# Hybrid gated linear attention layer with cross-attention and 32-expert top-4 MoE

A Trainium2 kernel in raw Bass, and a series of changes to it. Each change is traced through the code, then its result is given.

The kernel runs one layer over 256 tokens: gated linear-attention heads, cross-attention, and a mixture of 32 experts with four chosen per token. Every engine has its own instruction stream, and semaphores with explicit counts order the reads and writes of different engines. The expert part loops over the 32 experts and, inside each, over blocks of 64 rows. For a block the vector engine writes the selection matrix `sel`, the tensor engine gathers the rows into `bank_a`, and the expert's weight chunks, brought in once per expert, feed the gate, up and down products. The work is pipelined by one block: while block n is computed, the tensor engine transposes the previous block's `yT_sb` and `selg`, the scalar engine copies them to `yb` and `combT`, and `scatter` adds them into the four `bank_y` banks.

## The inputs

The reference program's inputs, by name, type and shape:

~~~text
x: float32 [1, 256, 1024]
mem: float32 [1, 256, 1024]
norm_mix_w: float32 [1, 1024]
w_in: float32 [1, 1024, 3600]
hg_lb_logits: float32 [2, 512]
hg_onorm_w: float32 [1, 128]
gla_w_gk2: float32 [1, 16, 256]
gla_b_gk: float32 [1, 256]
gla_onorm_w: float32 [1, 128]
w_out: float32 [1, 1024, 1024]
norm_xa_w: float32 [1, 1024]
norm_mem_w: float32 [1, 1024]
w_xq: float32 [1, 1024, 1024]
w_xkv: float32 [1, 1024, 2048]
w_xo: float32 [1, 1024, 1024]
norm_moe_w: float32 [1, 1024]
w_router: float32 [1, 1024, 32]
b_router: float32 [1, 32]
w_gate_up: float32 [1, 32, 1024, 2048]
b_gate_up: float32 [1, 32, 2048]
w_down: float32 [1, 32, 1024, 1024]
b_down: float32 [1, 32, 1024]
norm_final_w: float32 [1024]
~~~

## The kernel

This version passes the check below. Parts that the changes do not touch are left out, as marked.

~~~python
from contextlib import ExitStack
from types import SimpleNamespace
import numpy as np
import concourse.bass as bass
from concourse import mybir
F32 = mybir.dt.float32
I32 = mybir.dt.int32
U32 = mybir.dt.uint32
ALU = mybir.AluOpType
ACT = mybir.ActivationFunctionType
AX = mybir.AxisListType
P = 128
D = 1024
T = 256
NT = T // P
KT = D // P
EPS = 1e-6
CHUNK = 64
VD = 128
HEADS = 4
QT = 6
GKD = 64
RANK = 16
GATE_NORM = 16.0
C_HQ, C_HF, C_HI, C_HG, C_GQ, C_GV, C_GG, C_GLR = 0, 512, 1024, 1536, 2048, 2560, 3072, 3584
XH = 4
E = 32
TOPK = 4
LIMIT = 7.0
ALPHA = 1.702
ROWS = 64
MAXB = T // ROWS
CHUNKS = 12
GU_CHUNKS = KT
PW = 512
SLOTS = 6
PANELS = [("w_in", C_HF, "hf1"), ("w_in", C_HQ, "hq1"), ("w_in", C_GQ, "gk"), ("w_in", C_HI, "hi1"),
# ... lines 38 to 40 left out
LEVELS = [1, 2, 4, 8, 16, 32, 64, 128]
def four(name):
    return [f"{name}{t}{h}" for t in range(2) for h in range(2)]
def level_jobs(s):
    return [f"lv{s}_h{t}" for t in range(NT if s < P else 1)] + [f"lv{s}_g{half}" for half in range(2)]
JOBS = (four("xT") + ["hf0", "hf1", "glr", "z"] + four("mT") + ["hq0", "hq1", "fT0", "fT1", "b0", "b1", "b2", "gq", "gk"]
# ... lines 47 to 52 left out
SEMS = """x_in w_mix_in mem_in vec_in lb_in glr_in gk_bias_in router_in moe_row_in final_row_in bias_in
 consts_ready masks_ready s_zeroed x_squared x_normed mem_squared mem_normed lb_diff lb_exp f_ready lnf_ready
 z_abs z_exp z_ln g_ready hq_exp k_ready r_diff r_exp r_ready gate_exp gate_ready y_ready x1_squared x1_normed
 neg_max p_exp p_ready x2_squared h2_ready gate_max gate_exps chosen_ready nb_ready gates_ready up_gated mean_ready root_ln root_guess
 dve_step pool_step swiglu_step sel_ready xb_psum xb_ready yb0_psum yb0_ready comb_psum
 comb_ready yb1_psum yb1_ready gate_done g_clamped sig_ready act_ready selg_ready chunk_used yT_ready
 scattered out_summed out_squared out_ready stored""".split()
def build(nc, A, out):
    ctx = ExitStack()
    with ctx:
        ctx.enter_context(nc.allow_non_contiguous_dma("small vectors are laid out by feature"))
        def sb(name, cols, dt=F32, rows=P):
            return ctx.enter_context(nc.sbuf_tensor(name, [rows, cols], dt))
        sem = SimpleNamespace(**{n: ctx.enter_context(nc.semaphore(n)) for n in SEMS})
        bank_full = [ctx.enter_context(nc.semaphore(f"bank_full{b}")) for b in range(8)]
        bank_taken = [ctx.enter_context(nc.semaphore(f"bank_taken{b}")) for b in range(8)]
        panel_in = [ctx.enter_context(nc.semaphore(f"panel_in{s}")) for s in range(SLOTS)]
        chunk_in = [ctx.enter_context(nc.semaphore(f"chunk_in{k}")) for k in range(CHUNKS)]
        banks = [ctx.enter_context(nc.psum_tensor(f"bank{b}", [P, 512], F32)) for b in range(8)]
# ... lines 72 to 80 left out
        r_t = sb("r_levels", 2 * QT * T)
        s_t = sb("s_matrices", 2 * HEADS * 3 * P)
        tmp_t = sb("tmp", 1024)
        row_t = sb("rows", 1024)
# ... lines 85 to 94 left out
        def fm(t, off=0):
            return t[:, off:off + KT * T].rearrange("p (k t) -> p k t", t=T)
        def tm(t, off=0, n=D):
            return t[:, off:off + NT * n].rearrange("p (t n) -> p t n", n=n)
        small = region1
        x_res = tm(x_res_t)
# ... lines 101 to 120 left out
        sel = region7[:, 0:128].rearrange("p (t r) -> p t r", t=NT)[:, :, 0:ROWS]
        selg = region7[:, 128:256].rearrange("p (t r) -> p t r", t=NT)[:, :, 0:ROWS]
        xbT = region7[:, 256:256 + KT * ROWS].rearrange("p (k r) -> p k r", r=ROWS)
        combT = region7[0:ROWS, 768:768 + T]
        act_t, g_t, u_t, sg_t, yT_sb = (region7[:, c:c + KT * ROWS].rearrange("p (k r) -> p k r", r=ROWS)
                                        for c in range(1024, 3584, 512))
        yb = region7[0:ROWS, 3584:3584 + D]
# ... lines 128 to 131 left out
        R = r_t[:, :].rearrange("p (a k t) -> p a k t", a=2, t=T)
        o_tok = r_t[:, 0:NT * D].rearrange("p (t n) -> p t n", n=D)
        S = s_t[:, :].rearrange("p (h a i) -> p h a i", h=2 * HEADS, a=3)
        def S_gla(half):
            return S[:, HEADS + half::2, :, :]
        g_tok = tm(s_t, 0, 768)
        e_f = tm(s_t, 1536, 512)
# ... lines 139 to 159 left out
        def panel(n):
            s = n % SLOTS
            return ring[:, s * 4096:(s + 1) * 4096].rearrange("p (k n) -> p k n", n=PW)
        def chunk(k):
            return ring[:, k * 2048:(k + 1) * 2048]
        def bank_of(job):
            return banks[JOBS.index(job) % 8]
        def wait_full(eng, job):
            n = JOBS.index(job)
            eng.wait_ge(bank_full[n % 8], n // 8 + 1)
        def wait_taken(eng, job):
            n = JOBS.index(job)
            eng.wait_ge(bank_taken[n % 8], n // 8 + 1)
        def taken(ins, job):
            ins.then_inc(bank_taken[JOBS.index(job) % 8], 1)
        bank_y = [[banks[0], banks[1]], [banks[2], banks[3]]]
        bank_a, bank_g, bank_u, bank_d = banks[4], banks[5], banks[6], banks[7]
# ... lines 177 to 189 left out
            def load_chunk(e, k):
                if k < GU_CHUNKS:
                    src = A.w_gate_up[0, e, k * P:(k + 1) * P, :]
                    dst = chunk(k)
                else:
                    j = k - GU_CHUNKS
                    src = A.w_down[0, e, 2 * j * P:(2 * j + 2) * P, :].rearrange("(a p) n -> p a n", p=P)
                    dst = chunk(k).rearrange("p (a n) -> p a n", a=2)
                sp.dma_start(dst, src).then_inc(chunk_in[k], 16)
# ... lines 199 to 213 left out
        def _(pool):
            def by_feature(v):
                return v.rearrange("(k p) -> p k", p=P)
            pool.dma_start(w_mix, by_feature(A.norm_mix_w[0])).then_inc(sem.w_mix_in, 16)
            pool.dma_start(w_glr, A.w_in[0, :, C_GLR:C_GLR + RANK].rearrange("(k p) n -> p k n", p=P)).then_inc(sem.glr_in, 16)
# ... lines 219 to 221 left out
            steps = [0]
            def link(ins):
                steps[0] += 1
                ins.then_inc(sem.pool_step, 1)
                pool.wait_ge(sem.pool_step, steps[0])
            link(pool.memset(ident[:, :], 0.0))
# ... lines 228 to 265 left out
        def _(pe):
            done = [0]
            def begin(job):
                n = done[0]
                assert JOBS[n] == job, (JOBS[n], job)
                if n >= 8:
                    wait_taken(pe, JOBS[n - 8])
                return banks[n % 8]
            def end(ins):
                ins.then_inc(bank_full[done[0] % 8], 1)
                done[0] += 1
            def arrived(first_job_weight, c0):
                n = [p[:2] for p in PANELS].index((first_job_weight, c0))
                pe.wait_ge(panel_in[n % SLOTS], 16 * (n // SLOTS + 1))
                return panel(n)
            def transposes(prefix, src):
                for t in range(NT):
                    for h in range(2):
                        bk = begin(f"{prefix}{t}{h}")
                        for i in range(4):
                            k = 4 * h + i
                            last = pe.transpose(bk[:, i * P:(i + 1) * P], src[:, t, k * P:(k + 1) * P], ident[:, :])
                        end(last)
            def by_feature(job, w, m, rhs):
                bk = begin(job)
                for i in range(2):
                    for k in range(KT):
                        last = pe.matmul(bk[:, i * T:(i + 1) * T], w[:, k, (m + i) * P:(m + i + 1) * P], rhs[:, k, :],
                                         start=(k == 0), stop=(k == KT - 1))
                end(last)
            def by_token(job, w, t, lhs):
                bk = begin(job)
                for k in range(KT):
                    last = pe.matmul(bk[:, :], lhs[:, k, t * P:(t + 1) * P], w[:, k, :], start=(k == 0), stop=(k == KT - 1))
                end(last)
            def level(n):
                pe.wait_ge(sem.r_ready, n + 1)
                s = LEVELS[n]
                tiles = [(t, t) for t in range(NT)] if s < P else [(0, 1)]
                def scores(out_, rows, j, i):
                    return pe.matmul(out_, rows[:, j * P:(j + 1) * P], rows[:, i * P:(i + 1) * P], start=True, stop=True)
                for j, i in tiles:
                    bk = begin(f"lv{s}_h{j}")
                    for h in range(HEADS):
                        last = scores(bk[:, h * P:(h + 1) * P], R[:, n % 2, h, :], j, i)
                    end(last)
                for half in range(2):
                    bk = begin(f"lv{s}_g{half}")
                    for h in range(2):
                        rows = R[GKD * half:GKD * (half + 1), n % 2, HEADS + h, :]
                        for a, (j, i) in enumerate(tiles):
                            c = (h * len(tiles) + a) * P
                            last = scores(bk[:, c:c + P], rows, j, i)
                    end(last)
            pe.wait_ge(sem.consts_ready, 1)
            pe.wait_ge(sem.x_normed, NT)
            transposes("xT", xn)
# ... lines 323 to 381 left out
            for k in range(QT):
                for t in range(NT):
                    if k < HEADS:
                        c, n, rhs = t * 2 * HEADS + k, 1, ones[:, 0:1]
                    else:
                        c, n, rhs = t * 2 * HEADS + HEADS + 2 * (k - HEADS), 2, tri[:, CHUNK - 1::CHUNK]
                    last = pe.matmul(bk[:, c:c + n], R[:, 0, k, t * P:(t + 1) * P], rhs, start=True, stop=True)
            end(last)
            for job in level_jobs(64) + level_jobs(128) + ["hi0", "hi1", "gv0", "gv1"]:
                wait_taken(pe, job)
            for t in range(NT):
                for g, group in enumerate("hg"):
                    bk = begin(f"o{t}{group}")
                    for h in range(HEADS):
                        hh = g * HEADS + h
                        parts = [(0, 0)] if t == 0 else [(2, 0), (1, 1)]
                        for a, j in parts:
# ... lines 399 to 477 left out
            end(last)
            pe.wait_ge(sem.chosen_ready, 1)
            bk = begin("rank")
            pe.matmul(bk[:, 0:E], strict[:, :], chosen[:, 0, :], start=True, stop=True)
# ... lines 482 to 500 left out
                              start=True, stop=False, skip_group_check=True)
            def transposed(out_, in_, mode=True):
                return pe.matmul(out_, in_, ident[:, :], start=True, stop=True, is_transpose=mode, skip_group_check=True)
            def rows_of_block(h, bk, mode=True):
                for i in range(4):
                    last = transposed(bk[0:ROWS, i * P:(i + 1) * P], yT_sb[:, 4 * h + i, :], mode)
                return last
            def gates_of_block(bk, mode=True):
                for t in range(NT):
                    last = transposed(bk[0:ROWS, t * P:(t + 1) * P], selg[:, t, :], mode)
                return last
            def scatter(h):
                for t in range(NT):
                    last = pe.matmul(bank_y[t][h][:, :], combT[:, t * P:(t + 1) * P], yb[:, h * 512:(h + 1) * 512],
                                     start=False, stop=False, skip_group_check=True)
                return last
            with pe.Fori(0, E) as e:
                blocks = pe.value_load(table[0:1, bass.ds(e, 1)], min_val=1, max_val=MAXB)
                first = pe.value_load(table[0:1, bass.ds(e + E, 1)], min_val=0, max_val=MAXB * E)
                in_e = pe.snap(16 * e + 16)
                with pe.Fori(0, blocks) as c:
                    w0 = pe.snap(first + c)
                    w1 = pe.snap(first + c + 1)
                    pe.wait_ge(sem.sel_ready, w1)
                    for k in range(KT):
                        if k == KT // 2:
                            pe.wait_ge(sem.yT_ready, w0)
                        for t in range(NT):
                            last = pe.matmul(bank_a[:, k * ROWS:(k + 1) * ROWS], h2[:, t, k * P:(k + 1) * P], sel[:, t, :],
                                             start=(t == 0), stop=(t == NT - 1), skip_group_check=True)
                    last.then_inc(sem.xb_psum, 1)
                    rows_of_block(0, bank_d).then_inc(sem.yb0_psum, 1)
                    pe.wait_ge(sem.xb_ready, w1)
                    for k in range(GU_CHUNKS):
                        pe.wait_ge(chunk_in[k], in_e)
                        if k == 3:
                            pe.wait_ge(sem.selg_ready, w0)
                            pe.wait_ge(sem.yb0_ready, w1)
                        wk = chunk(k)
                        for m in range(16):
                            bk, i = (bank_g, m) if m < 8 else (bank_u, m - 8)
                            last = pe.matmul(bk[:, i * ROWS:(i + 1) * ROWS], wk[:, m * P:(m + 1) * P], xbT[:, k, :],
                                             start=(k == 0 and i == 0), stop=(k == KT - 1), skip_group_check=True)
                            if k == KT - 1 and m == 7:
                                last.then_inc(sem.gate_done, 1)
                        last.then_inc(sem.chunk_used, 1)
                        if k == 3:
                            gates_of_block(bank_d).then_inc(sem.comb_psum, 1)
                    rows_of_block(1, bank_a).then_inc(sem.yb1_psum, 1)
                    pe.wait_ge(sem.comb_ready, w1)
                    scatter(0)
                    pe.wait_ge(sem.yb1_ready, w1)
                    scatter(1)
                    pe.wait_ge(sem.act_ready, w1)
                    for j in range(CHUNKS - GU_CHUNKS):
                        pe.wait_ge(chunk_in[GU_CHUNKS + j], in_e)
                        wj = chunk(GU_CHUNKS + j)
                        for a in range(2):
                            f = 2 * j + a
                            for m in range(KT):
                                last = pe.matmul(bank_d[:, m * ROWS:(m + 1) * ROWS], wj[:, a * D + m * P:a * D + (m + 1) * P],
                                                 act_t[:, f, :], start=(f == 0 and m == 0), stop=(f == KT - 1), skip_group_check=True)
                        last.then_inc(sem.chunk_used, 1)
            total = pe.value_load(table[0:1, 3 * E:3 * E + 1], min_val=E, max_val=MAXB * E)
            total1 = pe.snap(total + 1)
            pe.wait_ge(sem.yT_ready, total)
            rows_of_block(0, bank_a, False)
            rows_of_block(1, bank_g, False).then_inc(sem.yb1_psum, 1)
            pe.wait_ge(sem.selg_ready, total)
            gates_of_block(bank_d, False).then_inc(sem.comb_psum, 1)
            pe.wait_ge(sem.yb1_ready, total1)
            pe.wait_ge(sem.comb_ready, total1)
            scatter(0)
            scatter(1).then_inc(sem.scattered, 1)
        @block.scalar
        def _(act):
            def fn(out_, in_, func, **kw):
                return nc.scalar.activation(out_, in_, func, **kw)
            def rows_squared(src, i, t, signal):
                fn(squares, src[:, t, :], ACT.Square, accum_out=ssq[:, i + t:i + t + 1]).then_inc(signal, 1)
                act.wait_ge(signal, t + 1)
            roots = [0]
            def root_guess(dst, mean):
                roots[0] += 1
                act.wait_ge(sem.mean_ready, roots[0])
                fn(dst, mean, ACT.Ln).then_inc(sem.root_ln, 1)
                act.wait_ge(sem.root_ln, roots[0])
                fn(dst, dst, ACT.Exp, scale=-0.5).then_inc(sem.root_guess, 1)
            def row_norm(i, t):
                root_guess(rstd[:, i + t:i + t + 1], ssq[:, i + t:i + t + 1])
            def take(job, dst, src=None, **kw):
                wait_full(act, job)
                src = bank_of(job)[:, :] if src is None else src
                taken(fn(dst, src, ACT.Copy, **kw), job)
            def tiles(job, n):
                return bank_of(job)[:, :].rearrange("p (k t) -> p k t", t=n)
            for t in range(NT):
                act.wait_ge(sem.x_in, 32)
# ... lines 599 to 622 left out
            for i in range(3):
                take(f"b{i}", bT[:, 2 * i:2 * i + 2, :], tiles(f"b{i}", T), scale=1.0 if i < 2 else 1.0 / GATE_NORM)
            take("gq", qT[:, 4:6, :], tiles("gq", T), scale=GKD ** -0.5)
            take("gk", kT[:, 4:6, :], tiles("gk", T))
            def decay(n):
                act.wait_ge(sem.r_diff, n + 1)
                fn(R[:, n % 2], R[:, n % 2], ACT.Exp).then_inc(sem.r_exp, 1)
            def gate_exp(name, i):
                for t in range(NT):
                    if i == 0:
                        wait_taken(act, f"hq{t}")
                    else:
                        act.wait_ge(sem.gate_ready, t + 1)
                    wait_full(act, f"{name}{t}")
                    fn(tmp[:, t, :], bank_of(f"{name}{t}")[:, :], ACT.Exp, scale=-1.0).then_inc(sem.gate_exp, 1)
# ... lines 638 to 656 left out
            for t in range(NT):
                take(f"xv0{t}", xv0[:, t, :])
            take("lv128_h0", S[:, 0:HEADS, 2, :], tiles("lv128_h0", P))
            for half in range(2):
                take(f"lv128_g{half}", S_gla(half)[:, :, 2, :], tiles(f"lv128_g{half}", P)[:, 0:2, :])
# ... lines 662 to 677 left out
            for t in range(NT):
                for h in range(2):
                    job = f"sc{t}{h}"
                    act.wait_ge(sem.neg_max, 2 * t + h + 1)
                    for i in range(2):
                        a = 2 * h + i
                        ins = fn(probs[:, t, a, :], bank_of(job)[:, i * T:(i + 1) * T], ACT.Exp,
                                 bias=nmax[:, t, a:a + 1], accum_out=psums[:, t, a:a + 1])
                    taken(ins, job)
            for h in range(XH):
                take(f"pT{h}", probsT[:, h], tiles(f"pT{h}", T))
# ... lines 689 to 705 left out
            with act.Fori(0, E) as e:
                blocks = act.value_load(table[0:1, bass.ds(e, 1)], min_val=1, max_val=MAXB)
                first = act.value_load(table[0:1, bass.ds(e + E, 1)], min_val=0, max_val=MAXB * E)
                with act.Fori(0, blocks) as c:
                    w1 = act.snap(first + c + 1)
                    act.wait_ge(sem.xb_psum, w1)
                    fn(xbT, bank_a[:, :].rearrange("p (k r) -> p k r", r=ROWS), ACT.Copy).then_inc(sem.xb_ready, 1)
                    act.wait_ge(sem.yb0_psum, w1)
                    fn(yb[:, 0:512], bank_d[0:ROWS, :], ACT.Copy).then_inc(sem.yb0_ready, 1)
                    act.wait_ge(sem.comb_psum, w1)
                    fn(combT, bank_d[0:ROWS, 0:T], ACT.Copy).then_inc(sem.comb_ready, 1)
                    act.wait_ge(sem.yb1_psum, w1)
                    fn(yb[:, 512:1024], bank_a[0:ROWS, :], ACT.Copy).then_inc(sem.yb1_ready, 1)
                    act.wait_ge(sem.g_clamped, w1)
                    fn(sg_t, g_t, ACT.Sigmoid, scale=ALPHA).then_inc(sem.sig_ready, 1)
                    act.wait_ge(sem.chunk_used, act.snap(CHUNKS * w1))
                    fn(yT_sb, bank_d[:, :].rearrange("p (k r) -> p k r", r=ROWS), ACT.Copy).then_inc(sem.yT_ready, 1)
            total1 = act.snap(act.value_load(table[0:1, 3 * E:3 * E + 1], min_val=E, max_val=MAXB * E) + 1)
            act.wait_ge(sem.yb1_psum, total1)
            fn(yb[:, 0:512], bank_a[0:ROWS, :], ACT.Copy).then_inc(sem.yb0_ready, 1)
            fn(yb[:, 512:1024], bank_g[0:ROWS, :], ACT.Copy).then_inc(sem.yb1_ready, 1)
            act.wait_ge(sem.comb_psum, total1)
            fn(combT, bank_d[0:ROWS, 0:T], ACT.Copy).then_inc(sem.comb_ready, 1)
            for t in range(NT):
# ... lines 730 to 734 left out
        def _(dve):
            v = nc.vector
            steps = [0]
            def link(ins):
                steps[0] += 1
                ins.then_inc(sem.dve_step, 1)
                dve.wait_ge(sem.dve_step, steps[0])
            def tiles(job, n):
                return bank_of(job)[:, :].rearrange("p (k t) -> p k t", t=n)
            roots = [0]
            def inv_rms(dst, src, n):
                roots[0] += 1
                v.tensor_scalar(src, src, 1.0 / n, EPS, ALU.mult, ALU.add).then_inc(sem.mean_ready, 1)
                dve.wait_ge(sem.root_guess, roots[0])
                t = newton[:, 0:src.shape[1]]
                link(v.tensor_tensor(t, src, dst, ALU.mult))
                link(v.tensor_tensor(t, t, dst, ALU.mult))
                link(v.tensor_scalar(t, t, -0.5, 1.5, ALU.mult, ALU.add))
                link(v.tensor_tensor(dst, dst, t, ALU.mult))
            def normalise(src, i, squared, signal):
                for t in range(NT):
                    dve.wait_ge(squared, t + 1)
                    inv_rms(rstd[:, i + t:i + t + 1], ssq[:, i + t:i + t + 1], D)
                    v.tensor_scalar(xn[:, t, :], src[:, t, :], rstd[:, i + t:i + t + 1], None, ALU.mult).then_inc(signal, 1)
            def weigh(prefix, dst, w):
                for t in range(NT):
                    for h in range(2):
                        job = f"{prefix}{t}{h}"
                        wait_full(dve, job)
                        taken(v.tensor_tensor(dst[:, 4 * h:4 * h + 4, t * P:(t + 1) * P], tiles(job, P),
                                              w[:, 4 * h:4 * h + 4].unsqueeze(2).broadcast_to([P, 4, P]), ALU.mult), job)
            def over_one_plus(dst, num, ex):
                link(v.tensor_scalar(ex, ex, 1.0, None, ALU.add))
                link(v.reciprocal(ex, ex))
                return v.tensor_tensor(dst, num, ex, ALU.mult)
            normalise(x_res, 0, sem.x_squared, sem.x_normed)
            dve.wait_ge(sem.w_mix_in, 16)
# ... lines 772 to 784 left out
            wait_full(dve, "z")
            ins = v.tensor_tensor(zb, tiles("z", 256), gk_bias.unsqueeze(1).broadcast_to([P, NT, 256]), ALU.add)
            taken(ins, "z")
            wait_taken(dve, "z")
            v.scalar_tensor_tensor(ez, zb, -1.0, zb, ALU.mult, ALU.min).then_inc(sem.z_abs, 1)
# ... lines 790 to 799 left out
            def halves(m, s):
                mm = m.rearrange("p k (b a r) -> p (k b) a r", a=2, r=s)
                return mm[:, :, 0, :], mm[:, :, 1, :]
            def by_chunk(m):
                return m.rearrange("p k (c r) -> p k c r", r=CHUNK)
            def differences(n):
                s = LEVELS[n]
# ... lines 807 to 810 left out
                if s < CHUNK:
# ... lines 812 to 815 left out
                    v.tensor_tensor(r2, b2, last, ALU.subtract).then_inc(sem.r_diff, 1)
                    return
                b, r = by_chunk(bT), by_chunk(Rn)
                ends = b[:, :, :, CHUNK - 1:CHUNK]
                def end_of(c):
                    return ends[:, :, c, :].broadcast_to([P, QT, CHUNK])
                if s == CHUNK:
                    for c in (0, 2):
                        v.tensor_tensor(r[:, :, c, :], end_of(c), b[:, :, c, :], ALU.subtract)
                        ins = v.tensor_copy(r[:, :, c + 1, :], b[:, :, c + 1, :])
                else:
                    v.tensor_tensor(r[:, :, 1, :], end_of(1), b[:, :, 1, :], ALU.subtract)
                    v.tensor_copy(r[:, :, 2, :], b[:, :, 2, :])
                    v.tensor_tensor(r[:, :, 3, :], b[:, :, 3, :], end_of(2), ALU.add)
                    link(v.tensor_tensor(r[:, :, 0, :], end_of(0), b[:, :, 0, :], ALU.subtract))
                    ins = v.tensor_tensor(r[:, :, 0, :], r[:, :, 0, :], end_of(1), ALU.add)
                ins.then_inc(sem.r_diff, 1)
            def decayed(n):
                s = LEVELS[n]
                r1, r2 = halves(R[:, n % 2], s)
                k1, _ = halves(kT, s)
                _, q2 = halves(qT, s)
                dve.wait_ge(sem.r_exp, n + 1)
                v.tensor_tensor(r1, r1, k1, ALU.mult)
                v.tensor_tensor(r2, r2, q2, ALU.mult).then_inc(sem.r_ready, 1)
            def take_scores(n):
                s = LEVELS[n]
                mask = masks[:, n, :].bitcast(I32)
                for t in range(NT):
                    job = f"lv{s}_h{t}"
                    wait_full(dve, job)
                    taken(v.copy_predicated(S[:, 0:HEADS, t, :], mask.unsqueeze(1).broadcast_to([P, HEADS, P]), tiles(job, P)), job)
                for half in range(2):
                    job = f"lv{s}_g{half}"
# ... lines 850 to 853 left out
            def gate(name, g):
                for t in range(NT):
                    job = f"{name}{t}"
                    dve.wait_ge(sem.gate_exp, 2 * g + t + 1)
                    dst = gates[:, t, g * 512:(g + 1) * 512]
                    taken(over_one_plus(dst, bank_of(job)[:, :], tmp[:, t, :]), job)
                    wait_taken(dve, job)
                    d4 = dst.rearrange("p (h n) -> p h n", n=VD)
                    v.tensor_tensor(d4, d4, onorm[:, g * VD:(g + 1) * VD].unsqueeze(1).broadcast_to([P, HEADS, VD]),
                                    ALU.mult).then_inc(sem.gate_ready, 1)
            for job in ("b0", "b1", "b2"):
# ... lines 865 to 882 left out
            for t in range(NT):
                for g, group in enumerate("hg"):
                    job = f"o{t}{group}"
                    wait_full(dve, job)
                    for h in range(HEADS):
                        hh = g * HEADS + h
                        ins = v.scalar_tensor_tensor(o_tok[:, t, hh * VD:(hh + 1) * VD], v_tok[:, t, hh * VD:(hh + 1) * VD],
                                                     dots[:, t, hh:hh + 1], bank_of(job)[:, h * VD:(h + 1) * VD], ALU.mult, ALU.add)
                    taken(ins, job)
                    wait_taken(dve, job)
                ot = o_tok[:, t, :]
# ... lines 894 to 896 left out
                inv_rms(hrms[:, t, :], hsq[:, t, :], VD)
                link(v.tensor_tensor(o8, o8, hrms[:, t, :].unsqueeze(2).broadcast_to([P, 2 * HEADS, VD]), ALU.mult))
                v.tensor_tensor(ot, ot, gates[:, t, :], ALU.mult).then_inc(sem.y_ready, 1)
            def add_rows(prefix):
                for h in range(2):
                    for t in range(NT):
                        job = f"{prefix}{h}{t}"
                        wait_full(dve, job)
                        dst = x_res[:, t, h * 512:(h + 1) * 512]
                        taken(v.tensor_tensor(dst, dst, bank_of(job)[:, :], ALU.add), job)
# ... lines 907 to 925 left out
                inv_rms(rstd[:, 6 + t:7 + t], ssq[:, 6 + t:7 + t], D)
                v.scalar_tensor_tensor(h2[:, t, :], x_res[:, t, :], rstd[:, 6 + t:7 + t], norm_row, ALU.mult,
                                       ALU.mult).then_inc(sem.h2_ready, 1)
            dve.wait_ge(sem.router_in, 32)
            wait_full(dve, "router")
            taken(v.tensor_tensor(logits, bank_of("router")[:, 0:NT * E].rearrange("p (t e) -> p t e", e=E),
                                  b_router.unsqueeze(1).broadcast_to([P, NT, E]), ALU.add), "router")
            wait_taken(dve, "router")
            for t in range(NT):
                link(v.max(top8[:, t, :], logits[:, t, :]))
            v.tensor_scalar(ngmax, top8[:, :, 0], -1.0, None, ALU.mult).then_inc(sem.gate_max, 1)
            for t in range(NT):
                link(v.max_index(idx8[:, t * 8:(t + 1) * 8], top8[:, t, :], logits[:, t, :]))
            link(v.tensor_copy(idxf, idx8[:, :].rearrange("p (t e) -> p t e", t=NT)))
            for r in range(TOPK):
                for t in range(NT):
                    if r == 0:
                        ins = v.tensor_scalar(chosen[:, t, :], iota[:, 0:E], idxf[:, t, r:r + 1], None, ALU.is_equal)
                    else:
                        ins = v.scalar_tensor_tensor(chosen[:, t, :], iota[:, 0:E], idxf[:, t, r:r + 1], chosen[:, t, :],
                                                     ALU.is_equal, ALU.add)
                    link(ins)
            v.memset(yT_sb, 0.0)
            v.memset(selg, 0.0).then_inc(sem.chosen_ready, 1)
            dve.wait_ge(sem.gate_exps, NT)
            link(v.tensor_tensor(gate_tok, gate_ex, chosen, ALU.mult))
            link(v.tensor_reduce(gsum, gate_tok, AX.X, ALU.add))
            link(v.reciprocal(gsum, gsum))
            v.tensor_tensor(gate_tok, gate_tok, gsum.unsqueeze(2).broadcast_to([P, NT, E]), ALU.mult).then_inc(sem.gates_ready, 1)
            wait_full(dve, "count")
            count = bank_of("count")[0:E, 0:1]
            link(v.tensor_scalar(nb_col, count, float(ROWS), 1.0, ALU.is_gt, ALU.add))
            for m in range(2, MAXB):
                ins = v.scalar_tensor_tensor(nb_col, count, float(m * ROWS), nb_col, ALU.is_gt, ALU.add)
                if m < MAXB - 1:
                    link(ins)
            taken(ins, "count")
            wait_full(dve, "rank")
            ins = v.scalar_tensor_tensor(rank_m, bank_of("rank")[:, 0:NT * E].rearrange("p (t e) -> p t e", e=E), 1.0, chosen,
                                         ALU.add, ALU.mult)
            taken(ins, "rank")
            wait_taken(dve, "rank")
            link(v.tensor_scalar(rank_m, rank_m, -1.0, None, ALU.add))
            wait_full(dve, "table")
            rows = bank_of("table")[0:1, 0:2 * E]
            link(v.tensor_copy(table_f[0:1, 0:2 * E], rows))
            v.tensor_copy(table[0:1, 0:2 * E], table_f[0:1, 0:2 * E])
            link(v.tensor_scalar(table_f[0:1, 2 * E:3 * E], table_f[0:1, E:2 * E], float(CHUNKS), -float(CHUNKS), ALU.mult, ALU.add))
            v.tensor_scalar(table[0:1, 2 * E:3 * E], table_f[0:1, 2 * E:3 * E], 0.0, None, ALU.max)
            taken(v.tensor_tensor(table[0:1, 3 * E:3 * E + 1], table_f[0:1, E - 1:E], table_f[0:1, 2 * E - 1:2 * E], ALU.add), "table")
            wait_taken(dve, "table")
            wait_taken(dve, "bias")
            with dve.Fori(0, E) as e:
                blocks = dve.value_load(table[0:1, bass.ds(e, 1)], min_val=1, max_val=MAXB)
                first = dve.value_load(table[0:1, bass.ds(e + E, 1)], min_val=0, max_val=MAXB * E)
                with dve.Fori(0, blocks) as c:
                    w0 = dve.snap(first + c)
                    w1 = dve.snap(first + c + 1)
                    rows = iota[:, bass.ds(c * ROWS, ROWS)]
                    dve.wait_ge(sem.xb_psum, w0)
                    for t in range(NT):
                        ins = v.tensor_scalar(sel[:, t, :], rows, rank_m[:, t, bass.ds(e, 1)], None, ALU.is_equal)
                    ins.then_inc(sem.sel_ready, 1)
                    dve.wait_ge(sem.gate_done, w1)
                    v.tensor_tensor(g_t, bank_g[:, :].rearrange("p (k r) -> p k r", r=ROWS),
                                    biasT[:, bass.ds(e, 1), 0:8].rearrange("p o m -> p (o m)").unsqueeze(2).broadcast_to([P, 8, ROWS]),
                                    ALU.add).then_inc(sem.swiglu_step, 1)
                    base = dve.snap(w0 * 3)
                    dve.wait_ge(sem.swiglu_step, base + 1)
                    v.tensor_scalar(g_t, g_t, LIMIT, None, ALU.min).then_inc(sem.g_clamped, 1)
                    dve.wait_ge(sem.chunk_used, CHUNKS * w0 + GU_CHUNKS)
                    v.tensor_tensor(u_t, bank_u[:, :].rearrange("p (k r) -> p k r", r=ROWS),
                                    biasT[:, bass.ds(e, 1), 8:16].rearrange("p o m -> p (o m)").unsqueeze(2).broadcast_to([P, 8, ROWS]),
                                    ALU.add).then_inc(sem.swiglu_step, 1)
                    dve.wait_ge(sem.swiglu_step, base + 2)
                    v.tensor_scalar(u_t, u_t, LIMIT, -LIMIT, ALU.min, ALU.max).then_inc(sem.swiglu_step, 1)
                    dve.wait_ge(sem.swiglu_step, base + 3)
                    dve.wait_ge(sem.g_clamped, w1)
                    v.scalar_tensor_tensor(u_t, u_t, 1.0, g_t, ALU.add, ALU.mult).then_inc(sem.up_gated, 1)
                    dve.wait_ge(sem.up_gated, w1)
                    dve.wait_ge(sem.sig_ready, w1)
                    v.tensor_tensor(act_t, u_t, sg_t, ALU.mult).then_inc(sem.act_ready, 1)
                    for t in range(NT):
                        ins = v.tensor_scalar(selg[:, t, :], rows, rank_m[:, t, bass.ds(e, 1)], gate_tok[:, t, bass.ds(e, 1)],
                                              ALU.is_equal, ALU.mult)
                    ins.then_inc(sem.selg_ready, 1)
            dve.wait_ge(sem.scattered, 1)
            for t in range(NT):
# ... lines 1014 to 1022 left out
_INS = ["x", "mem", "norm_mix_w", "w_in", "hg_lb_logits", "hg_onorm_w", "gla_w_gk2", "gla_b_gk", "gla_onorm_w", "w_out",
        "norm_xa_w", "norm_mem_w", "w_xq", "w_xkv", "w_xo", "norm_moe_w", "w_router", "b_router", "w_gate_up",
        "b_gate_up", "w_down", "b_down", "norm_final_w"]
def kernel(**inputs):
# ... lines 1027 to 1030 left out
    for name in _INS:
        a = np.ascontiguousarray(inputs[name])
        arrays[f"in_{name}"] = a
        aps[name] = nc.dram_tensor(f"in_{name}", a.shape, mybir.dt.from_np(a.dtype), kind="ExternalInput").ap()
    out = nc.dram_tensor("out_0", (1, T, D), F32, kind="ExternalOutput").ap()
    build(nc, SimpleNamespace(**aps), out)
    result = run_bass_kernel_spmd(nc, [arrays], core_ids=[0])
    return result.results[0]["out_0"]
~~~

## The check

Each version is built for the chip and then run in the instruction-level simulator with its race detector on. The run must end, and the outputs must be finite and agree with the reference within bounds. A version can fail by a data race (a PSUM bank conflict among them), a semaphore race, a deadlock, NaN or inf, wrong values, a read of memory that it has not written, or a refusal by the build. The simulator fills memory that was never written with NaN and refuses most reads of bytes that still belong to an earlier tile.

## Change 1, to the kernel above

~~~diff
--- before.py
+++ after.py
@@ -519,12 +519,11 @@
                 first = pe.value_load(table[0:1, bass.ds(e + E, 1)], min_val=0, max_val=MAXB * E)
                 in_e = pe.snap(16 * e + 16)
                 with pe.Fori(0, blocks) as c:
-                    w0 = pe.snap(first + c)
                     w1 = pe.snap(first + c + 1)
                     pe.wait_ge(sem.sel_ready, w1)
                     for k in range(KT):
                         if k == KT // 2:
-                            pe.wait_ge(sem.yT_ready, w0)
+                            pe.wait_ge(sem.yT_ready, w1)
                         for t in range(NT):
                             last = pe.matmul(bank_a[:, k * ROWS:(k + 1) * ROWS], h2[:, t, k * P:(k + 1) * P], sel[:, t, :],
                                              start=(t == 0), stop=(t == NT - 1), skip_group_check=True)
@@ -534,7 +533,7 @@
                     for k in range(GU_CHUNKS):
                         pe.wait_ge(chunk_in[k], in_e)
                         if k == 3:
-                            pe.wait_ge(sem.selg_ready, w0)
+                            pe.wait_ge(sem.selg_ready, w1)
                             pe.wait_ge(sem.yb0_ready, w1)
                         wk = chunk(k)
                         for m in range(16):
@@ -563,10 +562,10 @@
                         last.then_inc(sem.chunk_used, 1)
             total = pe.value_load(table[0:1, 3 * E:3 * E + 1], min_val=E, max_val=MAXB * E)
             total1 = pe.snap(total + 1)
-            pe.wait_ge(sem.yT_ready, total)
+            pe.wait_ge(sem.yT_ready, total1)
             rows_of_block(0, bank_a, False)
             rows_of_block(1, bank_g, False).then_inc(sem.yb1_psum, 1)
-            pe.wait_ge(sem.selg_ready, total)
+            pe.wait_ge(sem.selg_ready, total1)
             gates_of_block(bank_d, False).then_inc(sem.comb_psum, 1)
             pe.wait_ge(sem.yb1_ready, total1)
             pe.wait_ge(sem.comb_ready, total1)
@@ -944,9 +943,12 @@
                     else:
                         ins = v.scalar_tensor_tensor(chosen[:, t, :], iota[:, 0:E], idxf[:, t, r:r + 1], chosen[:, t, :],
                                                      ALU.is_equal, ALU.add)
-                    link(ins)
-            v.memset(yT_sb, 0.0)
-            v.memset(selg, 0.0).then_inc(sem.chosen_ready, 1)
+                    if (r, t) != (TOPK - 1, NT - 1):
+                        link(ins)
+            ins.then_inc(sem.chosen_ready, 1)
+            dve.wait_ge(sem.chosen_ready, 1)
+            v.memset(yT_sb, 0.0).then_inc(sem.yT_ready, 1)
+            v.memset(selg, 0.0).then_inc(sem.selg_ready, 1)
             dve.wait_ge(sem.gate_exps, NT)
             link(v.tensor_tensor(gate_tok, gate_ex, chosen, ALU.mult))
             link(v.tensor_reduce(gsum, gate_tok, AX.X, ALU.add))
@@ -982,7 +984,6 @@
                     w0 = dve.snap(first + c)
                     w1 = dve.snap(first + c + 1)
                     rows = iota[:, bass.ds(c * ROWS, ROWS)]
-                    dve.wait_ge(sem.xb_psum, w0)
                     for t in range(NT):
                         ins = v.tensor_scalar(sel[:, t, :], rows, rank_m[:, t, bass.ds(e, 1)], None, ALU.is_equal)
                     ins.then_inc(sem.sel_ready, 1)
~~~

The change has the memsets of yT_sb and selg signal yT_ready and selg_ready, raises the tensor engine's waits on those by one, signals chosen_ready from the last write of chosen, and drops the vector engine's xb_psum wait. Two things are to be checked: whether sel is rewritten only after the previous block's matmuls have read it, and whether every yT_ready and selg_ready wait matches its shifted count.

The gather of a block reads `sel` in 8 × 2 = 16 matmuls. Later in that block the tensor engine issues the `m == 7` matmul of the last gate and up chunk, which carries `last.then_inc(sem.gate_done, 1)`. The Trainium skill, page "TensorE: Matmul & The Clock Gate", states that matmuls start and complete in program order. The vector engine passes `dve.wait_ge(sem.gate_done, w1)` in block n before it reaches block n+1, so the 16 reads are over when it rewrites `sel`.

`yT_ready` takes 1 from `v.memset(yT_sb, 0.0)` and 1 from each block's scalar copy; `selg_ready` takes 1 from its memset and 1 from each block's `selg` writes. In block n the counts due are 1 + n, which is `w1`; after the loops they are 1 + `total`, which is `total1`. In block 0 only the memsets can supply the 1, since both per-block signals need later tensor work of that block. `chosen_ready` rises once, from the eighth write of `chosen`, after seven linked ones. Every wait matches its count.

Verdict: it passes the check.

Result: the version passed the check.

## Change 2, to the kernel above

~~~diff
--- before.py
+++ after.py
@@ -529,13 +529,11 @@
                             last = pe.matmul(bank_a[:, k * ROWS:(k + 1) * ROWS], h2[:, t, k * P:(k + 1) * P], sel[:, t, :],
                                              start=(t == 0), stop=(t == NT - 1), skip_group_check=True)
                     last.then_inc(sem.xb_psum, 1)
+                    pe.wait_ge(sem.yT_ready, w0)
                     rows_of_block(0, bank_d).then_inc(sem.yb0_psum, 1)
                     pe.wait_ge(sem.xb_ready, w1)
                     for k in range(GU_CHUNKS):
                         pe.wait_ge(chunk_in[k], in_e)
-                        if k == 3:
-                            pe.wait_ge(sem.selg_ready, w0)
-                            pe.wait_ge(sem.yb0_ready, w1)
                         wk = chunk(k)
                         for m in range(16):
                             bk, i = (bank_g, m) if m < 8 else (bank_u, m - 8)
@@ -545,6 +543,8 @@
                                 last.then_inc(sem.gate_done, 1)
                         last.then_inc(sem.chunk_used, 1)
                         if k == 3:
+                            pe.wait_ge(sem.selg_ready, w0)
+                            pe.wait_ge(sem.yb0_ready, w1)
                             gates_of_block(bank_d).then_inc(sem.comb_psum, 1)
                     rows_of_block(1, bank_a).then_inc(sem.yb1_psum, 1)
                     pe.wait_ge(sem.comb_ready, w1)
~~~

The change adds a second yT_ready wait of the tensor engine just before rows_of_block(0, bank_d), behind the one in the middle of the gather, and moves its selg_ready and yb0_ready waits from before to after the k == 3 matmuls. Two things are to be checked: whether bank_d and yT_sb are settled before rows_of_block uses them, and whether gates_of_block overwrites bank_d only after yb0 is copied and selg is written.

In block n, `rows_of_block(0, bank_d)` reads `yT_sb` and writes `bank_d`. The scalar engine's `fn(yT_sb, bank_d[:, :]...` reads that bank and writes that buffer, and raises `yT_ready` once per block, so `pe.wait_ge(sem.yT_ready, w0)` passes after n such copies. The added line stands directly before the transposes, so both are settled from block 1 on; in block 0 it asks for 0 wherever it stands, and the zeros of `v.memset(yT_sb, 0.0)` are ordered by `chosen_ready`. The gather matmuls ahead of it touch `h2`, `sel` and `bank_a` only. The awaited copy needs 12n counts of `chunk_used`, all issued in earlier blocks, so the wait can end.

The `k == 3` matmuls read `chunk(3)` and `xbT` and write `bank_g` and `bank_u`, as those of k = 0 to 2, each with its own chunk, do with neither wait. Behind them `pe.wait_ge(sem.selg_ready, w0)` requires n completed `selg` signals, and `pe.wait_ge(sem.yb0_ready, w1)` requires this block's copy of `bank_d` into `yb[:, 0:512]`. Only then does `gates_of_block(bank_d)` read `selg` and overwrite `bank_d`. Both uses remain ordered.

Verdict: it passes the check.

Result: the version passed the check.

## Change 3, to the kernel above

~~~diff
--- before.py
+++ after.py
@@ -982,7 +982,6 @@
                     w0 = dve.snap(first + c)
                     w1 = dve.snap(first + c + 1)
                     rows = iota[:, bass.ds(c * ROWS, ROWS)]
-                    dve.wait_ge(sem.xb_psum, w0)
                     for t in range(NT):
                         ins = v.tensor_scalar(sel[:, t, :], rows, rank_m[:, t, bass.ds(e, 1)], None, ALU.is_equal)
                     ins.then_inc(sem.sel_ready, 1)
~~~

The change removes the vector engine's wait on xb_psum at w0, which stood before it writes sel for a block. Two things are to be checked: whether the remaining waits order the previous block's matmul reads of sel before the vector engine's next write, and whether each block's matmuls into bank_a, behind sel_ready at w1, read the sel of that same block.

In block n the gather reads `sel` in 16 matmuls, and the tensor engine then issues 128 gate and up matmuls. One of them, at `k == KT - 1 and m == 7`, carries `last.then_inc(sem.gate_done, 1)`. By the page "TensorE: Matmul & The Clock Gate" of the Trainium skill, matmuls complete in program order, so count n+1 of `gate_done` comes after all 16 reads. The vector engine waits for that count with `dve.wait_ge(sem.gate_done, w1)` inside block n, and only afterwards reaches the `sel` writes of block n+1. In block 0 the removed wait asked for 0 and held nothing back.

For the other direction, the second of the two `sel` writes of a block signals `sel_ready`, so block n's content brings the count to n+1. `pe.wait_ge(sem.sel_ready, w1)` requires n+1 before the first gather matmul. The next content cannot be written until `gate_done` reaches n+1, behind that gather. Each block's matmuls therefore read their own `sel`.

Verdict: it passes the check.

Result: the version passed the check.

## Change 4, to the kernel above

~~~diff
--- before.py
+++ after.py
@@ -524,7 +524,7 @@
                     pe.wait_ge(sem.sel_ready, w1)
                     for k in range(KT):
                         if k == KT // 2:
-                            pe.wait_ge(sem.yT_ready, w0)
+                            pe.wait_ge(sem.yT_ready, w1)
                         for t in range(NT):
                             last = pe.matmul(bank_a[:, k * ROWS:(k + 1) * ROWS], h2[:, t, k * P:(k + 1) * P], sel[:, t, :],
                                              start=(t == 0), stop=(t == NT - 1), skip_group_check=True)
~~~

The change raises the tensor engine's wait on yT_ready in the middle of the gather matmuls from w0 to w1. Two things are to be checked: whether yT_ready can reach w1 before the tensor engine issues the rest of that block, and whether yT_sb, when rows_of_block(0, bank_d) reads it, holds the rows of the block that the later scatter expects.

The only printed line that raises `yT_ready` is the scalar engine's `fn(yT_sb, bank_d[:, :]...` at the end of each block; `v.memset(yT_sb, 0.0)` signals nothing, and the next memset raises `chosen_ready`. In the first block `w0` is 0, `w1` is 1 and `yT_ready` is 0. The tensor engine issues the 8 gather matmuls of k = 0 to 3 and then waits for 1.

The scalar engine must first pass `act.wait_ge(sem.xb_psum, w1)`, whose signal stands on the sixteenth gather matmul, behind the tensor engine's wait. Its copy into `yT_sb` also needs 12 counts of `chunk_used`, 8 from the gate and up chunks and 4 from the down chunks, all behind that wait too. The vector engine has sent `sel_ready` once and waits for `gate_done` at 1, again from a later matmul. The tensor engine waits for the scalar engine, which waits for the tensor engine.

`rows_of_block(0, bank_d)` follows the wait and is never issued, so its read of `yT_sb` does not occur. The first block stops every engine in the circle.

Verdict: it deadlocks.

Result: the version deadlocked.

~~~text
DeadlockException: Deadlock detected!
simulate(): machine quiescent with 46 timeline(s) still parked — deadlock:
  core 0 I-1310: parked on DeviceAcquire { device: Engine { engine: PE, component: WAIT_STAGE }, role: OTHER, parts: DeviceParts { mask: 65535, mode: 0 } }
  core 0 I-1310: parked on SemWait { wait: SyncWait { sync_type: semaphore, id: 168, ant_name: Some("yT_ready"), wait_mode: sem_ge_reg, wait_value: None, wait_reg: Some("PE_tmp_1298") }, receive_overhead_ns: 29 }
  core 0 I-1311: parked on DeviceAcquire { device: Engine { engine: PE, component: WAIT_STAGE }, role: OTHER, parts: DeviceParts { mask: 65535, mode: 0 } }
  core 0 I-1312: parked on DeviceAcquire { device: Engine { engine: PE, component: WAIT_STAGE }, role: OTHER, parts: DeviceParts { mask: 65535, mode: 0 } }
[cut]
~~~
